# A change to a kernel

A Trainium2 kernel in Tile for eight cores. Each change is traced through the code before it is run; then its result is given, and at the end why.

## The inputs

From the reference program:

~~~python
D_MODEL = 2048
BATCH = 1
SEQ = 256
DEPTH = 1
DIFF_WIDTH = D_MODEL // 2
SB_WIDTH = D_MODEL - DIFF_WIDTH
DIFF_QK_DIM = 64
DIFF_V_DIM = 2 * DIFF_QK_DIM
DIFF_HEADS = DIFF_WIDTH // DIFF_V_DIM
SB_HEAD_DIM = 128
SB_HEADS = SB_WIDTH // SB_HEAD_DIM
D_FF = 4 * D_MODEL
ROPE_THETA = 500000.0
ROPE_FRACTION_DEN = 4
BLOCK_Q = 128
NORM_EPS = 1e-6
NEG_INF = -1e30
PROJ_SPLITS = (
    2 * DIFF_HEADS * DIFF_QK_DIM,
    2 * DIFF_HEADS * DIFF_QK_DIM,
    DIFF_HEADS * DIFF_V_DIM,
    SB_HEADS * SB_HEAD_DIM,
    SB_HEADS * SB_HEAD_DIM,
    SB_HEADS * SB_HEAD_DIM,
)
PROJ_WIDTH = sum(PROJ_SPLITS)
kernel_name = "hymba_diff_stickbreaking_hybrid"
_first_inputs = setup_float32
_narrow_inputs = setup_float32
~~~

The reference program's inputs, by name, type and shape, before any split over the cores:

~~~text
x: bfloat16 [1, 256, 2048]
ln1: bfloat16 [1, 2048]
w_in: bfloat16 [1, 2048, 6144]
lambda_q1: bfloat16 [1, 64]
lambda_k1: bfloat16 [1, 64]
lambda_q2: bfloat16 [1, 64]
lambda_k2: bfloat16 [1, 64]
diff_head_norm: bfloat16 [1, 128]
sb_head_norm: bfloat16 [1, 128]
w_out: bfloat16 [1, 2048, 2048]
ln2: bfloat16 [1, 2048]
w_mlp_in: bfloat16 [1, 2048, 8192]
w_mlp_out: bfloat16 [1, 8192, 2048]
ln_f: bfloat16 [2048]
~~~

## The kernel

This version passes the check below. Lines that stand in the diff are not repeated here, as marked.

~~~python
import math
import numpy as np
import ml_dtypes
import concourse.bass as bass
from concourse import mybir
BF = mybir.dt.bfloat16
F32 = mybir.dt.float32
ACT = mybir.ActivationFunctionType
ALU = mybir.AluOpType
AX = mybir.AxisListType
NEG = -1e30
THETA = 500000.0
def input_shard_spec():
    every = ("core_a", "core_b", "hbm")
    return {
        "x": (None, None, every),
        "ln1": (None, every),
        "ln2": (None, every),
        "w_in": (None, None, every),
        "w_out": (None, None, every),
        "w_mlp_in": (None, None, every),
        "w_mlp_out": (None, every, None),
    }
def _tables():
    i = np.arange(128)
    cols = {}
    parts = []
    def put(name, a):
        start = sum(p.shape[1] for p in parts)
        parts.append(np.asarray(a, np.float32).reshape(128, -1))
        cols[name] = (start, start + parts[-1].shape[1])
    put("ident", np.eye(128))
    perm = np.zeros((128, 128))
    for u in (0, 64):
        for a in range(8):
            perm[u + a + 8, u + a] = 1
            perm[u + a, u + a + 8] = 1
    put("perm", perm)
    put("mdiff", np.where(i[None, :] <= i[:, None], 0.0, NEG))
    put("msb", np.where(i[:, None] < i[None, :], 0.0, NEG))
    put("later", (i[:, None] > i[None, :]) * 1.0)
    inv = THETA ** (-np.arange(0, 16, 2, dtype=np.float64) / 16)
    for t in range(2):
        pos = np.arange(128) + 128 * t
        ang = pos[None, :] * inv[:, None]
        c = np.ones((128, 128))
        s = np.zeros((128, 128))
        for u in (0, 64):
            c[u : u + 8] = np.cos(ang)
            c[u + 8 : u + 16] = np.cos(ang)
            s[u : u + 8] = -np.sin(ang)
            s[u + 8 : u + 16] = np.sin(ang)
        put(f"cos{t}", c)
        put(f"sin{t}", s)
    wide = np.zeros((128, 136))
    wide[i, (i % 16) * 8 + 7] = 1
# ... lines 57 to 62 stand in the diff
    x, w_in, w_out = ins["x"][0], ins["w_in"][0], ins["w_out"][0]
# ... lines 64 to 70 stand in the diff
        tc.sbuf_pool(name="sb", bufs=1) as sb,
        tc.psum_pool(name="ps", bufs=4) as ps,
        tc.manual_schedule(),
    ):
        def T(name, shape, dt=BF):
            return sb.tile(shape, dt, name=name)
        def acc(name):
            return ps.tile([128, 512], F32, name=name, tag="acc")
        def att(name, dt=F32):
            return ps.tile([128, 512 if dt == F32 else 1024], dt, name=name, tag="att")
        const = T("const", [128, ncol])
        def C(name):
            a, b = cols[name]
            return const[:, a:b]
        ident = C("ident")
        xs = T("xs", [128, 2, 256])
        win = T("win", [128, 16, 768])
        wo = T("wo", [128, 16, 256])
        wm1 = T("wm1", [128, 16, 1024])
        wm2 = T("wm2", [128, 8, 2048])
        vecA = T("vecA", [2, 128])
        vecB = T("vecB", [8, 128])
        lnf = T("lnf", [128, 256])
        paced = []
        def load(dst, src, window=5):
            d = nc.sync.dma_start(out=dst, in_=src)
            if len(paced) >= window:
                tc.add_manual_dep(
                    d.ins,
                    paced[-window].ins.name,
                    mybir.DependencyInfo(mybir.DependencyClass.Sync, mybir.DependencyReason.DATA),
                    reason="bounded queue of weight loads",
# ... lines 103 to 130 stand in the diff
        eps, one = kc[:, 0:1], kc[:, 1:2]
        ones32 = T("ones32", [128, 128], F32)
        nc.vector.memset(ones32[:], 1.0)
        ones16 = T("ones16", [128, 128])
        nc.vector.memset(ones16[:], 1.0)
        ident32 = T("ident32", [128, 128], F32)
        comb32 = T("comb32", [128, 128], F32)
        xsend = [T(f"xsend{t}", [128, 256 + 2 * t]) for t in range(2)]
        xr = [T(f"xr{t}", [128, 8, 256 + 2 * t]) for t in range(2)]
        ssq = T("ssq", [128, 2], F32)
        ssr = T("ssr", [128, 8, 2], F32)
        send = [T(f"send{t}", [128, 8, 128]) for t in range(2)]
        recv = [T(f"recv{t}", [128, 8, 128]) for t in range(2)]
        mixs = [[T(f"mixs{t}{h}", [128, 128]) for h in range(2)] for t in range(2)]
        mixr = [[T(f"mixr{t}{h}", [128, 8, 128]) for h in range(2)] for t in range(2)]
        xgs = [[T(f"xgs{t}{m}", [128, 128]) for m in range(2)] for t in range(2)]
        xgr = [[T(f"xgr{t}{m}", [128, 8, 128]) for m in range(2)] for t in range(2)]
        ress = [T(f"ress{t}", [128, 8, 2, 16]) for t in range(2)]
        resr = [T(f"resr{t}", [128, 8, 2, 16]) for t in range(2)]
        rss = [[T(f"rss{t}{q}", [128, 512]) for q in range(4)] for t in range(2)]
        rsr = [[T(f"rsr{t}{q}", [128, 512]) for q in range(4)] for t in range(2)]
        ys = [T(f"ys{t}", [128, 256]) for t in range(2)]
        yr = [T(f"yr{t}", [128, 8, 256]) for t in range(2)]
        qz = [T(f"qz{t}", [128, 2, 128]) for t in range(2)]
        shared = [*xr, ssr, *recv, *mixr[0], *mixr[1], *xgr[0], *xgr[1], *resr, *rsr[0], *rsr[1], *yr]
        with tc.collective(
            replica_groups=[list(range(8))], shared_outs=[s[:] for s in shared], sems=len(shared)
        ) as cc:
            sem_of = {id(s): cc.sems[n] for n, s in enumerate(shared)}
            def exchange(dst, src, **pattern):
                inc = cc.remote_dma_broadcast_einops(dst[:], src[:], remote_sem=sem_of[id(dst)], **pattern)
                cc.wait_inc(sem_of[id(dst)], inc, acquire=[dst[:]])
            def rsqrt(dst, src, scale, bias):
                nc.scalar.activation(dst, src, ACT.Ln, bias=bias, scale=scale)
                nc.scalar.activation(dst, dst, ACT.Exp, scale=-0.5)
            g1 = T("g1", [128, 2], F32)
            junk = T("junk", [128, 256])
            sc = 128.0**-0.5
            r1c = [T(f"r1c{t}", [128, 2], F32) for t in range(2)]
            r1b = [T(f"r1b{t}", [128, 128], F32) for t in range(2)]
# ... lines 171 to 183 stand in the diff
                        exchange(xr[0], xsend[0], repeat="R p f -> S p R f")
                    nc.scalar.activation(junk[:], xs[:, t], ACT.Square, accum_out=ssq[:, t : t + 1])
                exchange(ssr, ssq, repeat="R p t -> S p R t")
                nc.vector.tensor_copy(ident32[:], ident)
            def stage_x1():
                nc.gpsimd.tensor_copy(xsend[1][:, 256:258], win[:, 12, 0:2])
                exchange_x1()
            def exchange_x1():
                inc = cc.remote_dma_broadcast_einops(
                    xr[1][:, :, 0:256], xsend[1][:, 0:256], remote_sem=sem_of[id(xr[1])], repeat="R p f -> S p R f"
                )
                cc.wait_inc(sem_of[id(xr[1])], inc, acquire=[xr[1][:]])
            def stage_r():
                ss = T("ss", [128, 2], F32)
                nc.vector.tensor_reduce(ss[:], ssr[:].rearrange("p r t -> p t r"), AX.X, ALU.add)
                rsqrt(ss[:], ss[:], 1.0 / 2048, eps)
                p = att("pr1")
                for t in range(2):
                    nc.vector.tensor_copy(r1c[t][:, 0:1], ss[:, t : t + 1])
                    nc.vector.tensor_scalar(r1c[t][:, 1:2], ss[:, t : t + 1], sc, None, ALU.mult)
                    dg = T(f"dg{t}", [128, 128], F32)
                    nc.vector.tensor_scalar(dg[:], ident32[:], ss[:, t : t + 1], None, ALU.mult)
                    yield
                    nc.tensor.matmul(
                        p[:, t * 128 : t * 128 + 128],
                        lhsT=ones32[:],
                        rhs=dg[:],
                        start=(t == 0),
                        stop=True,
                        skip_group_check=True,
                    )
                for t in range(2):
                    nc.scalar.activation(r1b[t][:], p[:, t * 128 : t * 128 + 128], ACT.Copy)
            def stage_fold(t):
                eng = (nc.vector, nc.gpsimd)[t]
                for dst, tab in ((fc[t], f"cos{t}"), (fs_[t], f"sin{t}")):
                    eng.tensor_tensor(dst[:, 128:256], C(tab), r1b[t][:], ALU.mult)
                    eng.tensor_scalar(dst[:, 0:128], dst[:, 128:256], 0.125, None, ALU.mult)
            def proj(t):
                pa, pb = acc(f"ppa{t}"), acc(f"ppb{t}")
                def mm(k, j):
                    dst = (pa if j < 3 else pb)[:, (j % 3) * 128 : (j % 3) * 128 + 128]
                    nc.tensor.matmul(
                        dst,
                        lhsT=win[:, k, j * 128 : j * 128 + 128],
                        rhs=xr[t][:, k // 2, (k % 2) * 128 : (k % 2) * 128 + 128],
                        start=(k == 0 and j in (0, 3)),
                        stop=(k == 15),
                        skip_group_check=True,
                    )
                last = 15 if t == 0 else 12
                for k in range(last):
                    for j in range(6):
                        mm(k, j)
                    yield
                for js in ((0, 1, 2), (3, 4, 5)):
                    for k in range(last, 16):
                        for j in js:
# ... lines 242 to 277 stand in the diff
            lm = T("lm", [128, 8], F32)
            cf = T("cf", [128, 4], F32)
            eps_d = cf[:, 3:4]
            def load_vectors():
                nc.gpsimd.dma_start(out=vecB[0:2, :], in_=ins["ln2"][0].rearrange("(c p) -> c p", p=128))
                nc.gpsimd.dma_start(out=vecB[2:3, :], in_=ins["diff_head_norm"][:, :])
                nc.gpsimd.dma_start(out=vecB[3:4, :], in_=ins["sb_head_norm"][:, :])
                for n, nm in enumerate(("lambda_q1", "lambda_k1", "lambda_q2", "lambda_k2")):
                    nc.gpsimd.dma_start(out=vecB[4 + n : 5 + n, 0:64], in_=ins[nm][:, :])
                for t in range(2):
                    nc.gpsimd.memset(qz[t][:], 0.0)
                    nc.gpsimd.memset(send[t][:], 0.0)
            def stage_gains():
                p = att("pgB")
                nc.tensor.matmul(p[:, 0:8], lhsT=vecB[:], rhs=const[0:8, 0:8], start=True, stop=True)
                nc.vector.tensor_copy(gB[:], p[:, 0:8])
                nc.vector.tensor_scalar(gB[:, 2:3], gB[:, 2:3], 0.8, None, ALU.mult)
                nc.vector.tensor_tensor(lm[:, 0:1], gB[:, 4:5], gB[:, 5:6], ALU.mult)
                nc.vector.tensor_tensor(lm[:, 1:2], gB[:, 6:7], gB[:, 7:8], ALU.mult)
                yield
                p = att("plm")
                nc.tensor.matmul(p[:, 0:2], lhsT=ones32[:], rhs=lm[:, 0:2], start=True, stop=True)
                nc.scalar.activation(lm[:, 2:4], p[:, 0:2], ACT.Exp)
                nc.vector.scalar_tensor_tensor(lm[:, 4:5], lm[:, 3:4], -0.2, lm[:, 2:3], ALU.add, ALU.subtract)
                nc.vector.tensor_scalar(lm[:, 6:7], lm[:, 4:5], -1.0, 1.0, ALU.mult, ALU.max)
                nc.vector.tensor_tensor(lm[:, 6:7], lm[:, 6:7], lm[:, 4:5], ALU.max)
                nc.vector.reciprocal(cf[:, 0:1], lm[:, 6:7])
                nc.vector.tensor_tensor(cf[:, 1:2], lm[:, 4:5], cf[:, 0:1], ALU.mult)
                nc.vector.tensor_tensor(cf[:, 2:3], lm[:, 6:7], lm[:, 6:7], ALU.mult)
                nc.vector.tensor_scalar(cf[:, 3:4], cf[:, 0:1], cf[:, 0:1], 1e-6, ALU.mult, ALU.mult)
# ... lines 308 to 350 stand in the diff
                for u in range(2):
# ... lines 352 to 358 stand in the diff
                        nc.tensor.matmul(
                            dst, lhsT=ident, rhs=C("msb"), start=(kt == 0), stop=False, skip_group_check=True
                        )
                    nc.tensor.matmul(
                        dst, lhsT=got(kt, 4), rhs=qs[:], start=(kt == 0 and t == 1), stop=True, skip_group_check=True
                    )
# ... lines 365 to 380 stand in the diff
                    for kt in range(nk):
                        dst = pd[:, u * n128 + kt * 128 : u * n128 + kt * 128 + 128]
                        if kt == t:
                            nc.tensor.matmul(
                                dst,
                                lhsT=ident,
                                rhs=C("mdiff"),
                                start=(u == 0 and kt == 0),
                                stop=False,
                                skip_group_check=True,
                            )
                        nc.tensor.matmul(
                            dst,
                            lhsT=qz[t][:, u, :],
                            rhs=kr[kt][:],
                            start=(u == 0 and kt == 0 and t == 1),
                            stop=True,
                            skip_group_check=True,
                        )
# ... lines 400 to 409 stand in the diff
                    pd[:, 0 : 2 * n128].rearrange("p (u k) -> p u k", u=2),
                    AX.X,
# ... lines 412 to 421 stand in the diff
                        pd[:, u * n128 : u * n128 + n128],
                        ACT.Exp,
                        bias=sm[:, u : u + 1],
                        accum_out=sm[:, 2 + u : 3 + u],
                    )
                yield
                pss = att(f"pss{t}")
                nc.tensor.matmul(
                    pss[:, 0:n128], lhsT=C("later"), rhs=sp[:], start=True, stop=(t == 0), skip_group_check=True
                )
                if t == 1:
# ... lines 433 to 480 stand in the diff
                def head(h, m):
                    for r in range(8):
                        nc.tensor.matmul(
                            px[m][:, 0:128],
                            lhsT=wo[:, h * 8 + r, m * 128 : m * 128 + 128],
                            rhs=mixr[t][h][:, r, :],
                            start=False,
                            stop=(h == 0 and r == 7),
                        )
                for m in range(2):
                    nc.tensor.matmul(
                        px[m][:, 0:128], lhsT=xs[:, t, m * 128 : m * 128 + 128], rhs=ident, start=True, stop=False
                    )
                    head(1, m)
                yield
# ... lines 496 to 501 stand in the diff
                    exchange(xgr[t][m], xgs[t][m], repeat="R p f -> S p R f")
                    yield
                for m in range(2):
                    nc.vector.tensor_copy(ress[t][:, :, m, :], px[m][:, 0:128].rearrange("p (s t) -> p s t", s=8))
                exchange(resr[t], ress[t], rearrange="R p S m t -> S p R m t")
            uT = [T(f"uT{t}", [128, 8, 128]) for t in range(2)]
            def m1(t):
                for f4 in range(2):
                    p = acc(f"pm1{t}{f4}")
                    for m in range(2):
                        for f in range(4):
                            ff = f4 * 4 + f
                            for r in range(8):
                                nc.tensor.matmul(
                                    p[:, f * 128 : f * 128 + 128],
                                    lhsT=wm1[:, 2 * r + m, ff * 128 : ff * 128 + 128],
                                    rhs=xgr[t][m][:, r, :],
                                    start=(m == 0 and f == 0 and r == 0),
                                    stop=(m == 1 and r == 7),
                                    skip_group_check=True,
                                )
                            if f % 2 == 1:
                                if m == 1 and f == 3:
                                    ru = sb.tile([128, 4, 128], F32, name=f"ru{t}{f4}", tag="ru")
                                    nc.scalar.activation(ru[:].rearrange("p a b -> p (a b)"), p[:], ACT.Relu)
                                    nc.vector.tensor_tensor(uT[t][:, f4 * 4 : f4 * 4 + 4, :], ru[:], ru[:], ALU.mult)
                                yield
            def m2(t):
                for q in range(4):
                    p = acc(f"pm2{t}{q}")
                    for ff in range(8):
                        nc.tensor.matmul(
                            p[:],
                            lhsT=uT[t][:, ff, :],
                            rhs=wm2[:, ff, q * 512 : q * 512 + 512],
                            start=(ff == 0),
                            stop=(ff == 7),
                        )
                        if ff in (1, 3, 5):
                            yield
                    nc.scalar.activation(rss[t][q][:, 0:256], p[:, 0:256], ACT.Copy)
                    nc.vector.tensor_copy(rss[t][q][:, 256:512], p[:, 256:512])
                    exchange(rsr[t][q], rss[t][q], rearrange="R (S t) f -> S (R t) f")
                    yield
            x1f = [T(f"x1f{t}", [128, 256], F32) for t in range(2)]
            fst = T("fst", [128, 16], F32)
            def stage_res(t):
                xc = sb.tile([128, 2, 16, 8], BF, name=f"xc{t}", tag="xc")
                for m in range(2):
                    nc.gpsimd.tensor_copy(xc[:, m], resr[t][:, :, m, :].rearrange("p b t -> p t b"))
                yield
                p = att(f"px1{t}")
                for m in range(2):
                    nc.tensor.matmul(
                        p[:, m * 128 : m * 128 + 128],
                        lhsT=xc[:, m].rearrange("p t b -> p (t b)"),
                        rhs=ident,
                        start=(m == 0),
                        stop=True,
                        skip_group_check=True,
                    )
                nc.vector.tensor_copy(x1f[t][:], p[:, 0:256])
                s = fst[:, 8 * t : 8 * t + 1]
                nc.scalar.activation(junk[:, 0:256], x1f[t][:], ACT.Square, accum_out=s)
                yield
                p = att(f"pv1{t}")
                nc.tensor.matmul(p[:, 0:1], lhsT=comb32[:], rhs=s, start=True, stop=True)
                v = fst[:, 8 * t + 1 : 8 * t + 2]
                nc.vector.tensor_scalar(v, p[:, 0:1], 1.0 / 2048, 1e-6, ALU.mult, ALU.add)
                nc.vector.reciprocal(v, v)
            out_v = out.rearrange("(h r t) (b f) -> h (t b) r f", h=2, r=8, b=8)
            def stage_f(t):
                p = att(f"pf{t}")
                a = cols["wide"][0]
                for b in range(8):
                    nc.tensor.matmul(
                        p[:, 0:256],
                        lhsT=const[:, a + 7 - b : a + 135 - b],
                        rhs=rsr[t][b // 2][:, (b % 2) * 256 : (b % 2) * 256 + 256],
                        start=(b == 0),
                        stop=(b == 7),
                    )
                xf = sb.tile([128, 256], F32, name=f"xf{t}", tag="xf")
                nc.vector.scalar_tensor_tensor(
                    xf[:], p[:, 0:256], fst[:, 8 * t + 1 : 8 * t + 2], x1f[t][:], ALU.mult, ALU.add
                )
                s = fst[:, 8 * t + 2 : 8 * t + 3]
                nc.scalar.activation(junk[:, 0:256], xf[:], ACT.Square, accum_out=s)
                yl = sb.tile([128, 256], F32, name=f"yl{t}", tag="yl")
                nc.vector.tensor_tensor(yl[:], xf[:], lnf[:], ALU.mult)
                yield
                p2 = att(f"pf2{t}")
                nc.tensor.matmul(p2[:, 0:1], lhsT=comb32[:], rhs=s, start=True, stop=True)
                rf = fst[:, 8 * t + 3 : 8 * t + 4]
                rsqrt(rf, p2[:, 0:1], 1.0 / 2048, eps)
                nc.vector.tensor_scalar(ys[t][:], yl[:], rf, None, ALU.mult)
                exchange(yr[t], ys[t], repeat="R p f -> S p R f")
                nc.sync.dma_start(out=out_v[t, :, 0:4], in_=yr[t][:, 0:4])
                (nc.scalar if t else nc.sync).dma_start(out=out_v[t, :, 4:8], in_=yr[t][:, 4:8])
            def run(g, n=10**6):
                for _ in range(n):
# ... lines 603 to 642 stand in the diff
                run(m1a, n)
                run(a1, 1)
            run(m1a, 1)
            run(a1)
            run(m1a, 1)
            run(o1, 1)
            run(m1a, 1)
            run(o1)
            run(m1a)
            run(m1b, 2)
            res0, res1 = stage_res(0), stage_res(1)
            for r in (res0, res1):
                run(r, 1)
                run(m1b, 1)
                run(r, 1)
                run(m1b, 1)
                run(r)
                run(m1b, 1)
            run(m1b)
            run(m2a)
            run(m2b, 3)
            f0, f1 = stage_f(0), stage_f(1)
            run(f0, 1)
            run(m2b, 2)
            run(f0)
            run(m2b)
            run(f1)
~~~

## The check

Each version is built for the chip and then run in the instruction-level simulator with its race detector on. The run must end, and the outputs must be finite and agree with the reference within bounds. A version can fail by a data race, a semaphore race, a deadlock, NaN or inf, wrong values, a read of memory that it has not written, or a refusal by the build. The simulator fills memory that was never written with NaN and refuses most reads of bytes that still belong to an earlier tile. Tile gives a tile its slot at its first write; tiles of one tag take their slots in the order in which the code first writes them, while other ready work may be reordered; a deadlock over slots is found when the kernel is built.

## Change 1, to the kernel above

~~~diff
--- before.py
+++ after.py
@@ -57,6 +57,11 @@
     put("wide", wide)
     put("comb", (i[:, None] // 8 == i[None, :] // 8) * 1.0)
     return np.concatenate(parts, 1).astype(ml_dtypes.bfloat16), cols
+def _slot_table():
+    rows = []
+    for pid in range(8):
+        rows.append([(8 * n + pid) // 6 for n in range(6)] + [((pid * 3 + i) % 4) * 2 for i in range(3)] + [0])
+    return np.asarray(rows, np.int32)
 def kernel(tc, ins, outs):
     nc = tc.nc
     out = outs[0][0]
@@ -64,7 +69,8 @@
     w1, w2 = ins["w_mlp_in"][0], ins["w_mlp_out"][0]
     table, cols = _tables()
     ncol = table.shape[1]
-    early = cols["sin0"][1]
+    early, mid = cols["sin0"][1], cols["sin1"][1]
+    slot_dram = nc.inline_tensor(_slot_table(), name="slot_table")
     const_dram = nc.inline_tensor(table, name="const_table")
     E = mybir.EngineType
     with (
@@ -103,28 +109,48 @@
                 )
             paced.append(d)
         nc.vector.memset(vecB[:], 0.0)
-        nc.scalar.dma_start(out=vecA[:], in_=ins["ln1"][0].rearrange("(c p) -> c p", p=128))
+        nc.scalar.dma_start(out=const[:, 0:128], in_=const_dram[:, 0:128])
         nc.scalar.preload_act_table_set("natural_log_exp_and_others")
         nc.sync.dma_start(out=xs[:], in_=x.rearrange("(t p) c -> p t c", p=128))
-        nc.sync.dma_start(out=const[:, 0:128], in_=const_dram[:, 0:128])
+        nc.sync.dma_start(out=vecA[:], in_=ins["ln1"][0].rearrange("(c p) -> c p", p=128))
         win_v = w_in.rearrange("(k p) c -> p k c", p=128)
         for k in range(16):
-            load(win[:, k], win_v[:, k], 7)
+            load(win[:, k], win_v[:, k], 4 if k < 8 else 7)
         load(const[:, 128:early], const_dram[:, 128:early])
-        wo_v = w_out.rearrange("(k p) c -> p k c", p=128)
-        for a in (8, 0):
-            for k0, k1 in ((0, 3), (3, 6), (6, 8)):
-                load(wo[:, a + k0 : a + k1], wo_v[:, a + k0 : a + k1])
-        load(const[:, early:], const_dram[:, early:])
-        w1_v = w1.rearrange("(k p) c -> p k c", p=128)
-        for k in range(16):
-            load(wm1[:, k, 0:768], w1_v[:, k, 0:768])
-        for k0, k1 in ((0, 3), (3, 6), (6, 9), (9, 12), (12, 14), (14, 16)):
-            load(wm1[:, k0:k1, 768:1024], w1_v[:, k0:k1, 768:1024])
-        w2_v = w2.rearrange("(k p) c -> p k c", p=128)
-        for c0, c1 in ((0, 768), (768, 1536), (1536, 2048)):
-            for k in range(8):
-                load(wm2[:, k, c0:c1], w2_v[:, k, c0:c1])
+        def later_loads():
+            wo_v = w_out.rearrange("(k p) c -> p k c", p=128)
+            for a in (8, 0):
+                for k0, k1 in ((0, 3), (3, 6), (6, 8)):
+                    yield wo[:, a + k0 : a + k1], wo_v[:, a + k0 : a + k1]
+            yield const[:, early:mid], const_dram[:, early:mid]
+            w1_v = w1.rearrange("(k p) c -> p k c", p=128)
+            for k in (*range(0, 16, 2), *range(1, 16, 2)):
+                yield wm1[:, k, 0:768], w1_v[:, k, 0:768]
+            yield const[:, mid:], const_dram[:, mid:]
+            for k0, k1 in ((0, 3), (3, 6), (6, 9), (9, 12), (12, 14), (14, 16)):
+                yield wm1[:, k0:k1, 768:1024], w1_v[:, k0:k1, 768:1024]
+            w2_v = w2.rearrange("(k p) c -> p k c", p=128)
+            for c0, c1 in ((0, 768), (768, 1536), (1536, 2048)):
+                for k in range(8):
+                    yield wm2[:, k, c0:c1], w2_v[:, k, c0:c1]
+        rest = later_loads()
+        gate = []
+        def loads(n):
+            for _ in range(n):
+                nxt = next(rest, None)
+                if nxt is None:
+                    return
+                load(*nxt, 4)
+                if gate:
+                    tc.add_manual_dep(
+                        paced[-1].ins,
+                        gate.pop().ins.name,
+                        mybir.DependencyInfo(mybir.DependencyClass.Sync, mybir.DependencyReason.DATA),
+                        reason="let the exchange into the DMA queues first",
+                    )
+        def hold(inst):
+            gate[:] = [inst]
+            return inst
         kc = T("kc", [128, 4], F32)
         nc.vector.memset(kc[:, 0:1], 1e-6)
         nc.vector.memset(kc[:, 1:2], 1.0)
@@ -171,13 +197,18 @@
             fc = [T(f"fc{t}", [128, 256], F32) for t in range(2)]
             fs_ = [T(f"fs{t}", [128, 256], F32) for t in range(2)]
             def stage_x():
-                p = att("pg1")
-                nc.tensor.matmul(p[:, 0:2], lhsT=vecA[:], rhs=const[0:2, 0:2], start=True, stop=True)
-                nc.vector.tensor_copy(g1[:], p[:, 0:2])
+                ptr = [att(f"ptr{t}", BF) for t in range(2)]
                 for t in range(2):
-                    p = att(f"ptr{t}", BF)
                     for m in range(2):
-                        nc.tensor.transpose(p[:, m * 128 : m * 128 + 128], xs[:, t, m * 128 : m * 128 + 128], ident)
+                        nc.tensor.transpose(
+                            ptr[t][:, m * 128 : m * 128 + 128], xs[:, t, m * 128 : m * 128 + 128], ident
+                        )
+                    if t == 0:
+                        p = att("pg1")
+                        nc.tensor.matmul(p[:, 0:2], lhsT=vecA[:], rhs=const[0:2, 0:2], start=True, stop=True)
+                        nc.vector.tensor_copy(g1[:], p[:, 0:2])
+                for t in range(2):
+                    p = ptr[t]
                     nc.vector.tensor_scalar(xsend[t][:, 0:128], p[:, 0:128], g1[:, 0:1], None, ALU.mult)
                     nc.scalar.activation(xsend[t][:, 128:256], p[:, 128:256], ACT.Copy, scale=g1[:, 1:2])
                     if t == 0:
@@ -242,36 +273,34 @@
                             mm(k, j)
                     if js[0] == 0:
                         nc.scalar.activation(
-                            send[t][:, bass.ds(pair_act[0], 2), :],
+                            send[t][:, bass.ds(slots["act"][6], 2), :],
                             pa[:, 0:256].rearrange("p (a n) -> p a n", a=2),
                             ACT.Copy,
                         )
                         nc.scalar.activation(
-                            send[t][:, bass.ds(pair_act[1], 1), :].squeeze(1), pa[:, 256:384], ACT.Copy
+                            send[t][:, bass.ds(slots["act"][7], 1), :].squeeze(1), pa[:, 256:384], ACT.Copy
                         )
                     else:
-                        nc.vector.tensor_copy(send[t][:, bass.ds(pair_dve[0] + 1, 1), :].squeeze(1), pb[:, 0:128])
-                        nc.vector.tensor_copy(
-                            send[t][:, bass.ds(pair_dve[1], 2), :],
-                            pb[:, 128:384].rearrange("p (a n) -> p a n", a=2),
+                        nc.vector.tensor_copy(send[t][:, bass.ds(slots["dve2"][7] + 1, 1), :].squeeze(1), pb[:, 0:128])
+                        hold(
+                            nc.vector.tensor_copy(
+                                send[t][:, bass.ds(slots["dve2"][8], 2), :],
+                                pb[:, 128:384].rearrange("p (a n) -> p a n", a=2),
+                            )
                         )
                     yield
                 exchange(recv[t], send[t], rearrange="R p S f -> S p R f")
-            pair_act, pair_dve = [], []
             slots = {}
-            def registers():
-                def slot(pid, n):
-                    return (((pid + 8 * n) * 43) >> 8) & 7
-                pid = nc.scalar.partition_id()
-                pair_act.extend(nc.scalar.snap(((pid * 3 + i) & 3) * 2) for i in range(2))
-                pid = nc.vector.partition_id()
-                pair_dve.extend(nc.vector.snap(((pid * 3 + i) & 3) * 2) for i in (1, 2))
-                slots["dve"] = {3: nc.vector.snap(slot(pid, 3))}
-                pid = nc.tensor.partition_id()
-                slots["pe"] = {n: nc.tensor.snap(slot(pid, n)) for n in (0, 1, 2, 4, 5)}
-            def registers_pool():
-                pid = nc.gpsimd.partition_id()
-                slots["pool"] = {n: nc.gpsimd.snap((((pid + 8 * n) * 43) >> 8) & 7) for n in (0, 1)}
+            def registers(name, engine, c0, c1):
+                pid = nc.engines[engine].partition_id()
+                _, vals = nc.values_load_multi_w_load_instructions(
+                    slot_dram[bass.ds(pid, 1), c0:c1],
+                    engines=[engine],
+                    min_val=0,
+                    max_val=7 if c1 <= 6 else 6,
+                    skip_runtime_bounds_check_because="every entry of the constant table is in range",
+                )
+                slots[name] = {c0 + n: v for n, v in enumerate(vals)}
             def got(t, s, eng="pe"):
                 return recv[t][:, bass.ds(slots[eng][s], 1), :].squeeze(1)
             gB = T("gB", [128, 8], F32)
@@ -308,43 +337,48 @@
                 nc.vector.tensor_scalar(cf[:, 3:4], cf[:, 3:4], 1e-18, None, ALU.max)
             V = [T(f"V{t}", [128, 2, 128]) for t in range(2)]
             kr = [T(f"kr{t}", [128, 128]) for t in range(2)]
-            def head_norm(t, h, po, gain):
-                sq = T(f"sq{t}{h}", [128, 128])
-                nc.scalar.activation(sq[:], po, ACT.Square)
-                yield
-                pn = att(f"pn{t}{h}")
-                nc.tensor.matmul(pn[:, 0:128], lhsT=ones16[:], rhs=sq[:], start=True, stop=True)
-                o2 = T(f"o2{t}{h}", [128, 128], F32)
-                rr = T(f"rr{t}{h}", [128, 128], F32)
-                rsqrt(rr[:], pn[:, 0:128], 1.0 / 128, eps_d if h == 0 else eps)
-                if h == 0:
-                    fin = T(f"fin{t}", [128, 128], F32)
-                    nc.vector.tensor_scalar(fin[:], pn[:, 0:128], cf[:, 2:3], 3.4e38, ALU.mult, ALU.is_lt)
-                    nc.vector.scalar_tensor_tensor(o2[:], po, gain, fin[:], ALU.mult, ALU.mult)
-                else:
-                    nc.vector.tensor_scalar(o2[:], po, gain, None, ALU.mult)
-                nc.vector.tensor_tensor(mixs[t][h][:], o2[:], rr[:], ALU.mult)
-                exchange(mixr[t][h], mixs[t][h], repeat="R p f -> S p R f")
             def attention(t):
                 nk = t + 1
                 n128 = 128 * nk
+                po = [None, None]
+                def square(h):
+                    sq = T(f"sq{t}{h}", [128, 128])
+                    nc.scalar.activation(sq[:], po[h], ACT.Square)
+                    return sq
+                def head_norm(h, sq, gain):
+                    pn = att(f"pn{t}{h}")
+                    nc.tensor.matmul(pn[:, 0:128], lhsT=ones16[:], rhs=sq[:], start=True, stop=True)
+                    o2 = T(f"o2{t}{h}", [128, 128], F32)
+                    rr = T(f"rr{t}{h}", [128, 128], F32)
+                    rsqrt(rr[:], pn[:, 0:128], 1.0 / 128, eps_d if h == 0 else eps)
+                    if h == 0:
+                        fin = T(f"fin{t}", [128, 128], F32)
+                        nc.vector.tensor_scalar(fin[:], pn[:, 0:128], cf[:, 2:3], 3.4e38, ALU.mult, ALU.is_lt)
+                        nc.vector.scalar_tensor_tensor(o2[:], po[h], gain, fin[:], ALU.mult, ALU.mult)
+                    else:
+                        nc.vector.tensor_scalar(o2[:], po[h], gain, None, ALU.mult)
+                    hold(nc.vector.tensor_tensor(mixs[t][h][:], o2[:], rr[:], ALU.mult))
+                    exchange(mixr[t][h], mixs[t][h], repeat="R p f -> S p R f")
+                qs = T(f"qs{t}", [128, 128])
+                nc.vector.tensor_tensor(qs[:], got(t, 3, "dve"), r1b[t][:], ALU.mult)
                 pr = att(f"prope{t}")
-                for n in range(2):
+                for n in (1, 0):
                     nc.tensor.matmul(
                         pr[:, n * 128 : n * 128 + 128],
                         lhsT=C("perm"),
                         rhs=got(t, n),
-                        start=(n == 0),
+                        start=(n == 1),
                         stop=True,
                         skip_group_check=True,
                     )
-                qs = T(f"qs{t}", [128, 128])
-                nc.vector.tensor_tensor(qs[:], got(t, 3, "dve"), r1b[t][:], ALU.mult)
                 t1 = T(f"t1{t}", [128, 256], F32)
                 t2 = T(f"t2{t}", [128, 256], F32)
                 for n in (1, 0):
                     nc.gpsimd.tensor_tensor(
-                        t2[:, n * 128 : n * 128 + 128], got(t, n, "pool"), fc[t][:, n * 128 : n * 128 + 128], ALU.mult
+                        t2[:, n * 128 : n * 128 + 128],
+                        got(t, n, "pool"),
+                        fc[t][:, n * 128 : n * 128 + 128],
+                        ALU.mult,
                     )
                 nc.vector.tensor_tensor(t1[:], pr[:, 0:256], fs_[t][:], ALU.mult)
                 nc.vector.tensor_tensor(kr[t][:], t1[:, 128:256], t2[:, 128:256], ALU.add)
@@ -352,7 +386,6 @@
                     sl = slice(64 * u, 64 * u + 64)
                     nc.vector.tensor_tensor(qz[t][sl, u, :], t1[sl, 0:128], t2[sl, 0:128], ALU.add)
                 pz = att(f"pz{t}")
-                z = pz[:, 0:n128]
                 for kt in range(nk):
                     dst = pz[:, kt * 128 : kt * 128 + 128]
                     if kt == t:
@@ -365,16 +398,23 @@
                 pv = att(f"pv{t}", BF)
                 for n, s in enumerate((2, 5)):
                     nc.tensor.transpose(pv[:, n * 128 : n * 128 + 128], got(t, s), ident)
-                za = sb.tile([128, 256], F32, name=f"za{t}", tag="za")
-                zl = sb.tile([128, 256], F32, name=f"zl{t}", tag="zl")
-                zp = sb.tile([128, 256], F32, name=f"zp{t}", tag="zp")
-                zn = sb.tile([128, 256], F32, name=f"zn{t}", tag="zn")
+                za = sb.tile([128, 256], F32, name=f"za{t}", tag="za")[:, 0:n128]
+                ze = sb.tile([128, 256], F32, name=f"ze{t}", tag="ze")[:, 0:n128]
+                zl = sb.tile([128, 256], F32, name=f"zl{t}", tag="zl")[:, 0:n128]
+                zp = sb.tile([128, 256], F32, name=f"zp{t}", tag="zp")[:, 0:n128]
+                zn = sb.tile([128, 256], F32, name=f"zn{t}", tag="zn")[:, 0:n128]
+                kts = [slice(kt * 128, kt * 128 + 128) for kt in range(nk)]
                 for kt in range(nk):
-                    s_ = slice(kt * 128, kt * 128 + 128)
-                    nc.scalar.activation(za[:, s_], pz[:, s_], ACT.Abs, scale=r1c[kt][:, 1:2])
-                za, zl, zp, zn = (v[:, 0:n128] for v in (za, zl, zp, zn))
-                nc.scalar.activation(za, za, ACT.Exp, scale=-1.0)
-                nc.scalar.activation(zl, za, ACT.Ln, bias=one)
+                    nc.scalar.activation(za[:, kts[kt]], pz[:, kts[kt]], ACT.Abs, scale=r1c[kt][:, 1:2])
+                nc.scalar.activation(ze, za, ACT.Exp, scale=-1.0)
+                for kt in range(nk):
+                    nc.scalar.activation(zp[:, kts[kt]], pz[:, kts[kt]], ACT.Relu, scale=r1c[kt][:, 1:2])
+                nc.scalar.activation(zl, ze, ACT.Ln, bias=one)
+                nc.scalar.activation(
+                    V[t][:].rearrange("p a b -> p (a b)"), pv[:, 0:256], ACT.Copy, scale=r1c[t][:, 0:1]
+                )
+                nc.gpsimd.tensor_tensor(zn, zp, za, ALU.subtract)
+                nc.gpsimd.tensor_tensor(zn, zn, zl, ALU.subtract)
                 yield
                 pd = att(f"pd{t}")
                 for u in range(2):
@@ -400,10 +440,6 @@
                 sm = T(f"sm{t}", [128, 8], F32)
                 e = T(f"e{t}", [128, 2, n128], F32)
                 sp = T(f"sp{t}", [128, n128])
-                for kt in range(nk):
-                    s_ = slice(kt * 128, kt * 128 + 128)
-                    r = r1c[kt][:, 1:2]
-                    nc.vector.tensor_scalar(zp[:, s_], pz[:, s_], r, 0.0, ALU.mult, ALU.max)
                 nc.vector.tensor_tensor(sp[:], zp, zl, ALU.add)
                 nc.vector.tensor_reduce(
                     sm[:, 0:2],
@@ -412,10 +448,6 @@
                     ALU.max,
                     negate=True,
                 )
-                for kt in range(nk):
-                    s_ = slice(kt * 128, kt * 128 + 128)
-                    r = r1c[kt][:, 1:2]
-                    nc.vector.tensor_scalar(zn[:, s_], pz[:, s_], r, 0.0, ALU.mult, ALU.min)
                 for u in range(2):
                     nc.scalar.activation(
                         e[:, u, :],
@@ -433,48 +465,47 @@
                     nc.tensor.matmul(
                         pss[:, 0:128], lhsT=ones16[:], rhs=sp[:, 128:256], start=False, stop=True, skip_group_check=True
                     )
-                nc.gpsimd.tensor_tensor(zn, zn, zl, ALU.subtract)
                 nc.vector.tensor_tensor(zn, zn, pss[:, 0:n128], ALU.subtract)
                 at = T(f"at{t}", [128, n128])
                 nc.scalar.activation(at[:], zn, ACT.Exp)
-                nc.vector.tensor_scalar(
-                    V[t][:].rearrange("p a b -> p (a b)"), pv[:, 0:256], r1c[t][:, 0:1], None, ALU.mult
-                )
                 nc.vector.reciprocal(sm[:, 4:6], sm[:, 2:4])
                 nc.vector.tensor_tensor(sm[:, 6:8], sm[:, 4:6], cf[:, 0:2], ALU.mult)
                 nc.vector.tensor_scalar(e[:, 1, :], e[:, 1, :], sm[:, 7:8], None, ALU.mult)
                 w = T(f"w{t}", [128, n128])
                 nc.vector.scalar_tensor_tensor(w[:], e[:, 0, :], sm[:, 6:7], e[:, 1, :], ALU.mult, ALU.add)
                 yield
-                po1 = att(f"po{t}1")
+                p1_ = att(f"po{t}1")
+                po[1] = p1_[:, 0:128]
                 for kt in range(nk):
                     nc.tensor.matmul(
-                        po1[:, 0:128],
+                        po[1],
                         lhsT=V[kt][:, 1, :],
                         rhs=at[:, kt * 128 : kt * 128 + 128],
                         start=(kt == 0),
                         stop=(kt == nk - 1),
                     )
-                hn1 = head_norm(t, 1, po1[:, 0:128], gB[:, 3:4])
-                next(hn1)
+                sq1 = square(1)
+                yield
                 pw = att(f"pw{t}", BF)
                 wT = T(f"wT{t}", [128, n128])
                 for kt in range(nk):
                     nc.tensor.transpose(pw[:, kt * 128 : kt * 128 + 128], w[:, kt * 128 : kt * 128 + 128], ident)
                 nc.vector.tensor_copy(wT[:], pw[:, 0:n128])
-                yield
-                for _ in hn1:
-                    pass
-                po0 = att(f"po{t}0")
+                head_norm(1, sq1, gB[:, 3:4])
+                yield
+                p0_ = att(f"po{t}0")
+                po[0] = p0_[:, 0:128]
                 for kt in range(nk):
                     nc.tensor.matmul(
-                        po0[:, 0:128],
+                        po[0],
                         lhsT=V[kt][:, 0, :],
                         rhs=wT[:, kt * 128 : kt * 128 + 128],
                         start=(kt == 0),
                         stop=(kt == nk - 1),
                     )
-                yield from head_norm(t, 0, po0[:, 0:128], gB[:, 2:3])
+                sq0 = square(0)
+                yield
+                head_norm(0, sq0, gB[:, 2:3])
                 yield
             def stage_o(t):
                 px = [acc(f"px{t}{m}") for m in range(2)]
@@ -496,6 +527,7 @@
                 for m in range(2):
                     head(0, m)
                     if m == 0:
+                        gate[:] = []
                         nc.vector.tensor_scalar(xgs[t][0][:], px[m][:, 0:128], gB[:, 0:1], None, ALU.mult)
                     else:
                         nc.scalar.activation(xgs[t][1][:], px[m][:, 0:128], ACT.Copy, scale=gB[:, 1:2])
@@ -603,40 +635,50 @@
                     if next(g, StopIteration) is StopIteration:
                         return
             stage_x()
-            registers_pool()
             load_vectors()
-            registers()
+            registers("pool", E.Pool, 0, 2)
+            registers("act", E.Activation, 6, 9)
+            registers("dve", E.DVE, 3, 4)
+            registers("dve2", E.DVE, 6, 9)
             p0, p1 = proj(0), proj(1)
             run(p0, 4)
+            registers("pe", E.PE, 0, 6)
             rs = stage_r()
             run(rs, 1)
-            run(p0, 1)
+            run(p0, 2)
             run(rs)
-            stage_x1()
-            run(p0, 5)
+            run(p0, 3)
             gains = stage_gains()
             run(gains, 1)
-            run(p0, 2)
+            run(p0, 1)
             run(gains)
+            stage_x1()
             run(p0)
+            loads(9)
             stage_fold(0)
+            a0, a1 = attention(0), attention(1)
+            run(p1, 4)
+            for n in (2, 0, 3, 0):
+                run(a0, 1)
+                run(p1, n)
+            run(a0, 1)
+            loads(2)
+            run(p1, 1)
+            run(a0)
+            loads(2)
+            run(p1)
+            loads(4)
+            stage_fold(1)
             nc.gpsimd.dma_start(
                 out=lnf[:],
                 in_=ins["ln_f"].rearrange("(b f) -> b f", b=8).unsqueeze(0).to_broadcast([16, 8, 256]),
             )
-            nc.gpsimd.tensor_copy(comb32[:], C("comb"))
-            a0, a1 = attention(0), attention(1)
-            run(p1, 4)
-            for n in (2, 2, 2, 1, 1, 1):
-                run(a0, 1)
-                run(p1, n)
-            run(a0)
-            stage_fold(1)
-            run(p1)
             o0, o1 = stage_o(0), stage_o(1)
             run(o0, 1)
             run(a1, 1)
             run(o0)
+            loads(100)
+            nc.gpsimd.tensor_copy(comb32[:], C("comb"))
             run(a1, 2)
             m1a, m1b, m2a, m2b = m1(0), m1(1), m2(0), m2(1)
             for n in (1, 1, 1):
~~~

### Trace

1. Hunks in order.
 - `_slot_table` builds int32 [8,10]; `slot_dram` holds it inline; `mid = cols["sin1"][1]` splits the constant load.
 - const[:,0:128] moves to the scalar queue and vecA to sync; the win window becomes 4 for k < 8; later weight loads become a generator pulled by `loads(n)`, with `gate`/`hold` adding one dependency.
 - `stage_x` does both transposes, with pg1 between them (tag att).
 - `proj` indexes send with `slots[...]` and holds its last copy; `registers` loads values from DRAM.
 - `attention` gets inner `square` and `head_norm`, rope order (1, 0), a new tag ze, Relu on ScalarE, zn on GpSimd, and V written by ScalarE.
 - `stage_o` clears gate; the driver is reordered.

2. Table values. The old slot was `(((pid + 8 * n) * 43) >> 8) & 7`; the new one is `(8 * n + pid) // 6`. For pid 0, n = 1: 8·43 = 344, >>8 = 1, and 8//6 = 1. Middle, 23: 989>>8 = 3, and 23//6 = 3. Last, 47: 2021>>8 = 7, and 47//6 = 7. At the multiples 6, 12, 18, 24, 30, 36, 42 the products 258, 516, 774, 1032, 1290, 1548, 1806 give 1 to 7, and one below each they give 215, 473, 731, 989, 1247, 1505, 1763, that is 0 to 6. The formulas agree.

3. Pair slots. Columns 6, 7, 8 hold `((pid * 3 + i) % 4) * 2` for i = 0, 1, 2. ScalarE takes [6] and [7], as pair_act did (i = 0, 1). VectorE takes [7]+1 and [8], as pair_dve did (i = 1, 2). The maximum 6 leaves a width-2 slice ending at 8 and 6+1 = 7 as a width-1 index, so all stay inside eight slots. Keys: pool {0,1}, act {6,7,8}, dve {3}, dve2 {6,7,8}, pe {0..5}; `got` uses pe 0, 1, 2, 4, 5, dve 3 and pool 0, 1. Every lookup has a key.

4. Are registers traced before use? act and dve2 come before `proj` reaches its send writes. pe comes after `run(p0, 4)`, and the first PE `got` is in attention(0), much later. What `values_load_multi_w_load_instructions` accepts is not printed; the arguments are consistent with a [1, n] row, and the table is constant, so nothing writes it. The risk here is only an unseen builder rule.

5. Do constants get read ahead of their loads in program order? `loads(9)` yields six wo pieces, const[early:mid], and wm1 k = 0 and 2. It precedes stage_fold(1), which reads cos1/sin1, and stage_o, which reads wo. cos0, sin0, perm, masks and later are in `const[:, 128:early]`, loaded first. wide and comb lie past mid; `loads(100)` precedes `comb32` and stage_f. Total pieces: 6 + 1 + 16 + 1 + 6 + 24 = 54; the early calls pull 9 + 2 + 2 + 4 = 17, and loads(100) drains 37 and returns on None. wm1 evens then odds cover all 16 k; the six column pieces cover 768:1024. m1 and m2 start after that, so all their reads follow writes.

6. Can the gate form a cycle? `gate.pop()` names an instruction already traced, and the DMA depending on it is traced later. First trip: p0's final copy gates wo. Middle: attention(0)'s fifth piece runs head_norm(1), whose hold gates the following `loads(2)`; the final `run(a0)` gates the next two. Last: p1's copy gates `loads(4)`. `stage_o` empties the list before loads(100). Window edges too point backwards, to `paced[-window]`. Every added edge therefore runs forward in program order, and held instructions wait only on earlier ones.

7. stage_x slots. ptr0, ptr1 and pg1 are three att tiles against four slots. The g1 copy is traced before `tensor_scalar(xsend...)` reads g1, and `p = ptr[t]` rebinds the name. vecA and const[0:128] are written before, by tracked DMAs on different queues. exchange order for xr[0] stays after both halves of xsend[0].

8. att slots in attention. Order: prope, pz, pv, pd, pss, po1, pw, pn1, po0, pn0. pz now frees after the Relu and pv after V, both in the first piece, sooner than before. pd may take the fourth slot; pss reuses prope's, whose reader t1 is long traced. While po1 is kept for o2, pw and pn1 are live: three, and po0 fits. No first write waits on a reader traced after it. Acc: ppa1/ppb1 and px00/px01 need four of four, with p0's pair already evacuated.

9. Rope bank. n = 1 goes first with `start=(n == 1)`, so its clear precedes n = 0, which finds bits clear and overwrites. The Trainium skill's PSUM page gives, as one idiom for groups that share a bank, the clear on the first matmul issued there only; this follows it.

10. Values of zn. It was min(z,0) − zl; now Relu(z) − |z| − zl. z = 3 gives 3 − 3 = 0; z = −3 gives 0 − 3 = −3. A masked z near −1e29 gives −1e29, exp 0, with no inf. Is za still intact? Exp now writes `ze`, so the subtraction reads |z|. zp and za use the same scale r1c, so cancellation matches. `sp` takes zp + zl as before, and pz masking is unchanged.

11. Engine legality. GpSimd reads only zp, za, zl, zn in SBUF, respecting the rule that it has no PSUM access. ScalarE reads pv and pz from PSUM; a [128,1] scale is already used with g1. V is bf16 in SBUF. Relu and Abs: the Trainium skill's ScalarE page lists cheap functions as present in every set.

12. Single-slot tags. za, ze, zl, zp, zn are shared by t = 0 and 1; a1 starts after `run(a0)` finishes in the trace, so releases all precede the second first write. ze adds 1 KiB; the printed large buffers (win 24, wo 8, wm1 32, wm2 32 KiB) leave ample room.

13. head_norm. `po[h]` is set before `square(h)`, and po is per attention call, so t = 0 and 1 do not mix. Pieces of a0: seven yields, 4 + 1 then the rest; V and at are written before po. `gains`, which writes cf and gB, has run before. The old inner generator carried no waits of its own.

14. Moved stage_x1. It now follows gains, still before any p1 matmul reads xr[1]; columns 256:258 of xr[1] are never read by mm, whose range ends at 256. Its semaphore is used once. p0 pieces 4 + 2 + 3 + 1 then the rest exhaust the generator; p1 4 + 5 + 1 then the rest, before a1 reads recv[1].

15. Weighing. No printed line yields a race, cycle, stale read or changed value. The riskiest new access is the send/recv index loaded from `slot_dram`, closed by the equality of step 2 and the ranges of step 3. The loader call's acceptance remains the main doubt. The forecast is a pass.

Verdict before the run: it passes the check (chance of passing: 77 in 100).

### Result

The version passed the check.

## Why change 1 passed

A near version read memory that it had not written, or went out of bounds:

~~~text
concourse.bass_interp.WorkerFailure: Worker process crashed during simulation: 1 (exit code 1), 2 (exit code 1), 3 (exit code 1), 4 (exit code 1), 5 (exit code 1), 6 (exit code 1), 7 (exit code 1), 8 (exit code 1)
Worker 1 raised RuntimeError: Attempt to read data for sbuf tensor const_102 (id: 6) accessed memory that's uninitialized
(The other workers' errors are in this exception's `raised`, and on stderr.)
~~~

From that version to this one:

~~~diff
--- before.py
+++ after.py
@@ -70,5 +70,5 @@
     table, cols = _tables()
     ncol = table.shape[1]
-    early = cols["sin0"][1]
+    early, mid = cols["sin0"][1], cols["sin1"][1]
     slot_dram = nc.inline_tensor(_slot_table(), name="slot_table")
     const_dram = nc.inline_tensor(table, name="const_table")
@@ -123,8 +123,9 @@
                 for k0, k1 in ((0, 3), (3, 6), (6, 8)):
                     yield wo[:, a + k0 : a + k1], wo_v[:, a + k0 : a + k1]
+            yield const[:, early:mid], const_dram[:, early:mid]
             w1_v = w1.rearrange("(k p) c -> p k c", p=128)
             for k in (*range(0, 16, 2), *range(1, 16, 2)):
                 yield wm1[:, k, 0:768], w1_v[:, k, 0:768]
-            yield const[:, early:], const_dram[:, early:]
+            yield const[:, mid:], const_dram[:, mid:]
             for k0, k1 in ((0, 3), (3, 6), (6, 9), (9, 12), (12, 14), (14, 16)):
                 yield wm1[:, k0:k1, 768:1024], w1_v[:, k0:k1, 768:1024]
~~~

The easiest place to break is the split constant load. The `load` calls after the first constant piece are now traced only when `loads(n)` pulls them, so a table column must be pulled before the first instruction traced to read it. `stage_fold(1)` reads cos1 and sin1, which lie between `early` and `mid`. Before it the driver calls `loads` with 9, 2, 2 and 4: seventeen pieces. In this version `yield const[:, early:mid], const_dram[:, early:mid]` is the seventh piece, after six of wo, so the first `loads(9)` traces it and Tile orders the fold behind it. The wide and comb columns, from `mid` on, come twenty-fourth; `loads(100)` traces them before `comb32` and stage_f read them.

In the near version `yield const[:, early:], const_dram[:, early:]` stood behind six wo and sixteen wm1 pieces, twenty-third of 53. Seventeen pulls reach only the eleventh wm1 piece, so the fold was traced with no earlier writer of those bytes and nothing for it to wait on. The message names `const_102` as uninitialized; no instruction is printed, but every other reader of `const` is traced behind its load in both versions, so the reader is `stage_fold(1)`. The deciding rule, that Tile orders a read only behind a write already traced, is borne out by the two runs: the same fold fails with its piece traced after it and passes with the piece traced before it.

On a chip. No chip run of this version is shown, and a pass in the simulator leaves that open.

The trace in hindsight. The forecast was right. Step 5 decided it: it pulled the generator by hand, found const[early:mid] inside `loads(9)` and the rest inside `loads(100)`, and set both before their readers. Its counts hold on recount: 6 + 1 + 16 + 1 + 6 + 24 = 54 pieces, 17 pulled early, 37 left. Steps 2, 3, 6, 8 and 14 also recount: slot table, pair slots, gate trips, att order, and p1 pieces 4 + 5 + 1. Step 4 rested on a left-out builder, the acceptance of `values_load_multi_w_load_instructions`; the pass settles that doubt for this build and for the simulator.

To carry over. When eager loads become a generator pulled in counted steps, count the pieces pulled before each first read of every slice, and check that the slice's piece falls within that count.
